# Bank-drain accounting for the QKV and retention value tiles, and preparation of PSUM for the packed sample tile

A Trainium2 kernel in raw Bass, reviewed for correctness before it was run.

## The reference

~~~python
import jax, jax.numpy as jnp
from jax import lax
import numpy as np
D_MODEL = 1024
BATCH = 1
SEQ = 1024
DEPTH = 2
DEC_BATCH = 8
DEC_SEQ = 1
PAST_LEN = 256
PAGE_SIZE = 128
N_MIXERS = 2
N_A_LAYERS = (DEPTH + 1) // 2
N_B_LAYERS = DEPTH // 2
WINDOWS = (128, 512, 2048)
DILATIONS = (1, 4, 16)
N_GROUPS = 3
A_HEADS = 8
A_HEAD_DIM = 64
A_BLOCK = 128
R_HEADS = 4
R_QK_DIM = D_MODEL // R_HEADS
R_V_DIM = 2 * R_QK_DIM
R_CHUNK = 128
FFN_HIDDEN = ((8 * D_MODEL + 3 * 256 - 1) // (3 * 256)) * 256
ROPE_THETA = 10000.0
EPS = 1e-6
kernel_name = "dilated_window_retention_hybrid_step"
def rmsnorm(x, g):
    xf = x.astype(jnp.float32)
    y = xf * lax.rsqrt(jnp.mean(xf * xf, axis=-1, keepdims=True) + EPS)
    return (y * g.astype(jnp.float32)).astype(x.dtype)
def rope(x, pos):
    half = x.shape[-1] // 2
    inv = ROPE_THETA ** (-jnp.arange(half, dtype=jnp.float32) / half)
    ang = pos.astype(jnp.float32)[:, None] * inv[None, :]
    shp = (pos.shape[0],) + (1,) * (x.ndim - 3) + (half,)
    cos = jnp.cos(ang).reshape(shp)
    sin = jnp.sin(ang).reshape(shp)
    xf = x.astype(jnp.float32)
    x1, x2 = xf[..., :half], xf[..., half:]
    return jnp.concatenate([x1 * cos - x2 * sin, x2 * cos + x1 * sin], axis=-1).astype(x.dtype)
def swiglu(h, w_gate, w_up, w_down):
    return (jax.nn.silu(h @ w_gate) * (h @ w_up)) @ w_down
def a_project(h, pos, w_qkv, q_norm, k_norm):
    B, S, _ = h.shape
    p = (h @ w_qkv).reshape(B, S, N_GROUPS, 3, A_HEADS, A_HEAD_DIM)
    q = rmsnorm(p[:, :, :, 0], q_norm[:, None, :])
    k = rmsnorm(p[:, :, :, 1], k_norm[:, None, :])
    q = rope(q, pos) * (A_HEAD_DIM ** -0.5)
    k = rope(k, pos)
    return q, k, p[:, :, :, 2]
def dilated_band_attention(q, k, v, dil, n_rel):
    B, S, H, Dh = q.shape
    L = S // dil
    N = B * dil
    def to_sub(t):
        return t.reshape(B, L, dil, H, Dh).transpose(0, 2, 1, 3, 4).reshape(N, L, H, Dh)
    nb = -(-L // A_BLOCK)
    pad = nb * A_BLOCK - L
    qb = jnp.pad(to_sub(q), ((0, 0), (0, pad), (0, 0), (0, 0))).reshape(N, nb, A_BLOCK, H, Dh)
    def band(t):
        tb = jnp.pad(to_sub(t), ((0, 0), (A_BLOCK, pad), (0, 0), (0, 0))).reshape(N, nb + 1, A_BLOCK, H, Dh)
        return jnp.concatenate([tb[:, :-1], tb[:, 1:]], axis=2)
    kb, vb = band(k), band(v)
    s = jnp.einsum('nbqhd,nbkhd->nbhqk', qb, kb, preferred_element_type=jnp.float32)
    bi = jnp.arange(nb)[:, None, None]
    qi = jnp.arange(A_BLOCK)[None, :, None]
    kj = jnp.arange(2 * A_BLOCK)[None, None, :]
    dist = A_BLOCK + qi - kj
    kpos = bi * A_BLOCK + kj - A_BLOCK
    valid = (dist >= 0) & (dist <= n_rel) & (kpos >= 0)
    s = jnp.where(valid[:, None], s, -jnp.inf)
    m = jnp.max(s, axis=-1)
    p = jnp.exp(s - m[..., None])
    l = jnp.sum(p, axis=-1)
    acc = jnp.einsum('nbhqk,nbkhd->nbqhd', p, vb.astype(jnp.float32))
    def from_sub(t):
        t = t.reshape((N, nb * A_BLOCK) + t.shape[3:])[:, :L]
        tail = t.shape[2:]
        t = t.reshape((B, dil, L) + tail)
        return jnp.swapaxes(t, 1, 2).reshape((B, S) + tail)
    return from_sub(acc), from_sub(jnp.swapaxes(m, 2, 3)), from_sub(jnp.swapaxes(l, 2, 3))
def combine_groups(accs, ms, ls):
    m_all = jnp.stack(ms)
    w = jnp.exp(m_all - jnp.max(m_all, axis=0))
    num = jnp.einsum('gbshd,gbsh->bshd', jnp.stack(accs), w)
    den = jnp.sum(jnp.stack(ls) * w, axis=0)
    return num / den[..., None]
def mixer_a_prompt(h, w_qkv, q_norm, k_norm, w_o):
    B, S, _ = h.shape
    q, k, v = a_project(h, jnp.arange(S), w_qkv, q_norm, k_norm)
    accs, ms, ls, rows = [], [], [], []
    for g in range(N_GROUPS):
        acc, m, l = dilated_band_attention(q[:, :, g], k[:, :, g], v[:, :, g],
                                           DILATIONS[g], WINDOWS[g] // DILATIONS[g])
        accs.append(acc); ms.append(m); ls.append(l)
        keep = min(WINDOWS[g], S)
        rows.append(jnp.stack([k[:, :, g], v[:, :, g]], axis=2)[:, S - keep:])
    o = combine_groups(accs, ms, ls).astype(h.dtype).reshape(B, S, A_HEADS * A_HEAD_DIM)
    return o @ w_o, rows
def mixer_a_sample(h, bufs, w_qkv, q_norm, k_norm, w_o):
    B, T, _ = h.shape
    q, k, v = a_project(h, PAST_LEN + jnp.arange(T), w_qkv, q_norm, k_norm)
    accs, ms, ls, new_bufs = [], [], [], []
    for g in range(N_GROUPS):
        buf = bufs[g]
        Lg = buf.shape[1]
        cat = jnp.concatenate([buf, jnp.stack([k[:, :, g], v[:, :, g]], axis=2).astype(buf.dtype)], axis=1)
        n_rel = WINDOWS[g] // DILATIONS[g]
        ridx = Lg + jnp.arange(T)[:, None] - DILATIONS[g] * jnp.arange(n_rel + 1)[None, :]
        kv = jnp.take(cat, jnp.maximum(ridx, 0), axis=1)
        s = jnp.einsum('bthd,btjhd->bthj', q[:, :, g], kv[:, :, :, 0], preferred_element_type=jnp.float32)
        s = jnp.where((ridx >= 0)[None, :, None, :], s, -jnp.inf)
        m = jnp.max(s, axis=-1)
        p = jnp.exp(s - m[..., None])
        accs.append(jnp.einsum('bthj,btjhd->bthd', p, kv[:, :, :, 1].astype(jnp.float32)))
        ms.append(m); ls.append(jnp.sum(p, axis=-1))
        new_bufs.append(cat[:, T:])
    o = combine_groups(accs, ms, ls).astype(h.dtype).reshape(B, T, A_HEADS * A_HEAD_DIM)
    return o @ w_o, new_bufs
def retention_log_decay():
    return jnp.log1p(-jnp.exp2(-5.0 - jnp.arange(R_HEADS, dtype=jnp.float32)))
def retention_chunk(state, q, k, v, log_decay):
    C = q.shape[2]
    idx = jnp.arange(C, dtype=jnp.float32)
    rel = idx[:, None] - idx[None, :]
    dmask = jnp.where(rel >= 0, jnp.exp(jnp.maximum(rel, 0.0) * log_decay[:, None, None]), 0.0)
    q_decay = jnp.exp((idx + 1.0)[None, :] * log_decay[:, None])
    k_decay = jnp.exp((C - 1.0 - idx)[None, :] * log_decay[:, None])
    inter = jnp.einsum('bhcd,bhde->bhce', q, state) * q_decay[None, :, :, None]
    scores = jnp.einsum('bhid,bhjd->bhij', q, k) * dmask[None]
    o = inter + jnp.einsum('bhij,bhje->bhie', scores, v)
    new_state = state * jnp.exp(C * log_decay)[None, :, None, None] + \
        jnp.einsum('bhjd,bhje->bhde', k * k_decay[None, :, :, None], v)
    return o, new_state
def r_project(h, pos, w_in):
    B, S, _ = h.shape
    p = h @ w_in
    nqk, nv = R_HEADS * R_QK_DIM, R_HEADS * R_V_DIM
    q = p[..., :nqk].reshape(B, S, R_HEADS, R_QK_DIM)
    k = p[..., nqk:2 * nqk].reshape(B, S, R_HEADS, R_QK_DIM)
    v = p[..., 2 * nqk:2 * nqk + nv].reshape(B, S, R_HEADS, R_V_DIM)
    gate = p[..., 2 * nqk + nv:]
    q = rope(q, pos)
    k = rope(k, pos) * (R_QK_DIM ** -0.5)
    return q, k, v, gate
def r_output(o, gate, out_norm, w_o):
    B, S = o.shape[:2]
    y = rmsnorm(o, out_norm).reshape(B, S, R_HEADS * R_V_DIM)
    y = y * jax.nn.silu(gate.astype(jnp.float32))
    return y.astype(gate.dtype) @ w_o
def mixer_b_prompt(h, w_in, out_norm, w_o):
    B, S, _ = h.shape
    q, k, v, gate = r_project(h, jnp.arange(S), w_in)
    lg = retention_log_decay()
    nc = S // R_CHUNK
    def chunks(t):
        return t.astype(jnp.float32).reshape(B, nc, R_CHUNK, R_HEADS, t.shape[-1]).transpose(1, 0, 3, 2, 4)
    def step(state, qkv):
        o, st = retention_chunk(state, qkv[0], qkv[1], qkv[2], lg)
        return st, o
    s0 = jnp.zeros((B, R_HEADS, R_QK_DIM, R_V_DIM), jnp.float32)
    s_final, o = lax.scan(step, s0, (chunks(q), chunks(k), chunks(v)))
    o = o.transpose(1, 0, 3, 2, 4).reshape(B, S, R_HEADS, R_V_DIM)
    return r_output(o, gate, out_norm, w_o), s_final
def mixer_b_sample(h, state, w_in, out_norm, w_o):
    B, T, _ = h.shape
    q, k, v, gate = r_project(h, PAST_LEN + jnp.arange(T), w_in)
    def heads_first(t):
        return t.astype(jnp.float32).transpose(0, 2, 1, 3)
    o, new_state = retention_chunk(state.astype(jnp.float32), heads_first(q), heads_first(k),
                                   heads_first(v), retention_log_decay())
    return r_output(o.transpose(0, 2, 1, 3), gate, out_norm, w_o), new_state
def setup_inputs(seed: int = 0) -> dict:
    key = jax.random.key(seed)
    ks = jax.random.split(key, 24)
    f32 = jnp.float32
    def nrm(k, shape, scale):
        return scale * jax.random.normal(k, shape, f32)
    a_width = A_HEADS * A_HEAD_DIM
    r_in = R_HEADS * (2 * R_QK_DIM + 2 * R_V_DIM)
    return {
        "x_prompt": nrm(ks[0], (BATCH, SEQ, D_MODEL), 1.0),
        "x_sample": nrm(ks[1], (DEC_BATCH, DEC_SEQ, D_MODEL), 1.0),
        "cache_kv_g0": nrm(ks[2], (N_A_LAYERS, DEC_BATCH, min(WINDOWS[0], PAST_LEN), 2, A_HEADS, A_HEAD_DIM), 1.0),
        "cache_kv_g1": nrm(ks[3], (N_A_LAYERS, DEC_BATCH, min(WINDOWS[1], PAST_LEN), 2, A_HEADS, A_HEAD_DIM), 1.0),
        "cache_kv_g2": nrm(ks[4], (N_A_LAYERS, DEC_BATCH, min(WINDOWS[2], PAST_LEN), 2, A_HEADS, A_HEAD_DIM), 1.0),
        "state_retention": nrm(ks[5], (N_B_LAYERS, DEC_BATCH, R_HEADS, R_QK_DIM, R_V_DIM), 1.0),
        "mix_norm": 1.0 + nrm(ks[6], (DEPTH, D_MODEL), 0.1),
        "ffn_norm": 1.0 + nrm(ks[7], (DEPTH, D_MODEL), 0.1),
        "a_w_qkv": nrm(ks[8], (N_A_LAYERS, D_MODEL, N_GROUPS * 3 * a_width), D_MODEL ** -0.5),
        "a_q_norm": 1.0 + nrm(ks[9], (N_A_LAYERS, N_GROUPS, A_HEAD_DIM), 0.1),
        "a_k_norm": 1.0 + nrm(ks[10], (N_A_LAYERS, N_GROUPS, A_HEAD_DIM), 0.1),
        "a_w_o": nrm(ks[11], (N_A_LAYERS, a_width, D_MODEL), a_width ** -0.5),
        "r_w_in": nrm(ks[12], (N_B_LAYERS, D_MODEL, r_in), D_MODEL ** -0.5),
        "r_out_norm": 1.0 + nrm(ks[13], (N_B_LAYERS, R_HEADS, R_V_DIM), 0.1),
        "r_w_o": nrm(ks[14], (N_B_LAYERS, R_HEADS * R_V_DIM, D_MODEL), (R_HEADS * R_V_DIM) ** -0.5),
        "f_w_gate": nrm(ks[15], (DEPTH, D_MODEL, FFN_HIDDEN), D_MODEL ** -0.5),
        "f_w_up": nrm(ks[16], (DEPTH, D_MODEL, FFN_HIDDEN), D_MODEL ** -0.5),
        "f_w_down": nrm(ks[17], (DEPTH, FFN_HIDDEN, D_MODEL), FFN_HIDDEN ** -0.5),
    }
def reference(x_prompt, x_sample, cache_kv_g0, cache_kv_g1, cache_kv_g2, state_retention,
              mix_norm, ffn_norm, a_w_qkv, a_q_norm, a_k_norm, a_w_o,
              r_w_in, r_out_norm, r_w_o, f_w_gate, f_w_up, f_w_down):
    xp, xs = x_prompt, x_sample
    caches = (cache_kv_g0, cache_kv_g1, cache_kv_g2)
    kv_p = [[] for _ in range(N_GROUPS)]
    kv_s = [[] for _ in range(N_GROUPS)]
    ret_p, ret_s = [], []
    for i in range(DEPTH):
        hp = rmsnorm(xp, mix_norm[i])
        hs = rmsnorm(xs, mix_norm[i])
        j = i // N_MIXERS
        if i % N_MIXERS == 0:
            yp, rows = mixer_a_prompt(hp, a_w_qkv[j], a_q_norm[j], a_k_norm[j], a_w_o[j])
            ys, bufs = mixer_a_sample(hs, [c[j] for c in caches], a_w_qkv[j], a_q_norm[j], a_k_norm[j], a_w_o[j])
            for g in range(N_GROUPS):
                kv_p[g].append(rows[g])
                kv_s[g].append(bufs[g])
        else:
            yp, sp = mixer_b_prompt(hp, r_w_in[j], r_out_norm[j], r_w_o[j])
            ys, ss = mixer_b_sample(hs, state_retention[j], r_w_in[j], r_out_norm[j], r_w_o[j])
            ret_p.append(sp)
            ret_s.append(ss)
        xp = xp + yp
        xs = xs + ys
        xp = xp + swiglu(rmsnorm(xp, ffn_norm[i]), f_w_gate[i], f_w_up[i], f_w_down[i])
        xs = xs + swiglu(rmsnorm(xs, ffn_norm[i]), f_w_gate[i], f_w_up[i], f_w_down[i])
    return (xp, xs,
            jnp.stack(kv_p[0]), jnp.stack(kv_s[0]),
            jnp.stack(kv_p[1]), jnp.stack(kv_s[1]),
            jnp.stack(kv_p[2]), jnp.stack(kv_s[2]),
            jnp.stack(ret_p), jnp.stack(ret_s))
_drawn_inputs = setup_inputs
def setup_inputs(seed=0):
    import zlib
    import numpy as np
    out = dict(_drawn_inputs(seed))
    spreads = {}
    factors = {'a_q_norm': 2.956}
    for name, (base, spread) in spreads.items():
        noise = np.random.default_rng([zlib.crc32(name.encode()), seed]).standard_normal(out[name].shape)
        drawn = base * np.exp(spread * noise) if base else spread * noise
        out[name] = __import__('jax').numpy.asarray(drawn.astype(out[name].dtype))
    for name, factor in factors.items():
        out[name] = (out[name] * factor).astype(out[name].dtype)
    return out
~~~

## The kernel before

This version read memory that it had not written, or went out of bounds:

~~~text
RuntimeError: Attempt to read data for psum tensor ps (id: 1) accessed memory that's partially uninitialized
~~~

Parts that the change does not touch are left out, as marked.

~~~python
from contextlib import ExitStack
import concourse.bass as bass
from concourse import mybir
F32 = mybir.dt.float32
F32R = mybir.dt.float32r
ALU = mybir.AluOpType
ACT = mybir.ActivationFunctionType
AX = mybir.AxisListType
P = 128
D = 1024
KC = D // P
NS, NP = 8, 1024
T = NS + NP
TG = 3
TS = T // TG
MT = 1 + NP // P
UW = 2048
HC = UW // KC
G, H, DH = 3, 8, 64
AW = H * DH
RH, RQ, RV = 4, 256, 512
FF = 2816
FG = FF // HC
EPS = 1e-6
NB = 6
SLOTS = 3
CS = 3
RS = 4
QKV_J, WO_J, FFN_J, R1_J, RO_J = 6 * MT, 8 * TG, 12 + 8 * TG, 12 + 2 * MT + 12, 8 * TG
J_QKV = 0
J_WO = J_QKV + G * QKV_J
J_FFN0 = J_WO + WO_J
J_R1 = J_FFN0 + FG * FFN_J
J_RO = J_R1 + RH * R1_J
J_FFN1 = J_RO + RH * RO_J
U_QKV = 0
U_WO = U_QKV + 6 * G
U_FFN0 = U_WO + 3
U_R1 = U_FFN0 + 3 * FG
U_RO = U_R1 + 6 * RH
U_FFN1 = U_RO + 3 * RH
UNITS = U_FFN1 + 3 * FG
AU = G * NP // P
M_ORDER = (1, 2, 0, 3, 4, 5, 6, 7, 8)
PAIRS = 3 * G
TILES = PAIRS * MT
QB, RW = 3, 3
AT_PIECES = [2 if a // 8 == 2 else 1 for a in range(AU)]
AT_PREV = [1 <= a < 8 or 8 <= a < 16 and a % 2 == 1 for a in range(AU)]
QS = 4
HEAD_ORDER = (2, 4, 3, 5, 0, 6, 1, 7)
TURN_ORDER = (1, 2, 0, 3)
EXP_ORDER = (2, 3, 4, 5, 0, 1, 6, 7)
T_ORDER = (1, 2, 0)
C_ORDER = (2, 3, 4, 5, 6, 7, 0, 1)
OUT_TILES = [(0, 1, 2), (3, 4, 5), (6, 7)]
def free(j, i=0, per=0):
    return i * (per // NB) + (j // NB + 1)
def drain(j, i=0, per=0):
    return i * (per // NB) + (j // NB + 2)
def chunk_slot(ch):
# ... lines 62 to 64 left out
def tile_stores(n):
    return 4 if M_ORDER[n % MT] == 0 else 1
def stores_to(n, b):
    return sum(tile_stores(x) for x in range(b, n, QB))
def r_stores_to(n, b):
# ... lines 70 to 75 left out
def trunk(nc, x, w, c, kv_cache, state_in, y, kv_p, kv_s, ret_p, ret_s, scratch):
    qkv_dram, acc_dram, q_dram, k_dram, v_dram, g_dram = scratch
    ctx = ExitStack()
    def sb(name, shape, dt=F32, scope=None):
        return (scope or ctx).enter_context(nc.sbuf_tensor(name, shape, dt))
    def sem(name):
        return ctx.enter_context(nc.semaphore(name))
# ... lines 83 to 118 left out
    B = ExitStack()
# ... lines 120 to 122 left out
    B = ExitStack()
# ... lines 124 to 133 left out
    A = ExitStack()
    hH = sb("hH", [P, KC, T], F32R, A)
    hL = sb("hL", [P, KC, T], F32R, A)
    B = ExitStack()
# ... lines 138 to 143 left out
    A = ExitStack()
    bS = sb("bS", [P, 2, NS, H], scope=A)
    bl = sb("bl", [NS * H, 4], scope=A)
    B = ExitStack()
# ... lines 148 to 167 left out
    B = ExitStack()
# ... lines 169 to 176 left out
    A = ExitStack()
# ... lines 178 to 205 left out
    ps = ctx.enter_context(nc.psum_tensor("ps", [P, 8, 512], F32))
# ... lines 207 to 209 left out
    job_done = sem("job_done")
    drained = [sem(f"drained{b}") for b in range(NB)]
    xr_loaded = [sem(f"xr_loaded{k}") for k in range(3)]
    x_loaded = [sem(f"x_loaded{t}") for t in range(TG)]
    const_loaded = sem("const_loaded")
    table_loaded = sem("table_loaded")
    sq_ready, sq_used, sum_done = sem("sq_ready"), sem("sq_used"), sem("sum_done")
    root_ready, recip_ready = sem("root_ready"), sem("recip_ready")
    h_hi, h_lo = sem("h_hi"), sem("h_lo")
    ms_done, row_sum, e_ready, tok_root, tok_ready = sem("ms_done"), sem("row_sum"), sem("e_ready"), sem("tok_root"), sem("tok_ready")
    head_sq, root_q = sem("head_sq"), sem("root_q")
    rope_step, rope_done = sem("rope_step"), sem("rope_done")
    stored = [sem(f"stored{b}") for b in range(QB)]
    gs_ready, us_ready = sem("gs_ready"), sem("us_ready")
    hid_hi, hid_ready = sem("hid_hi"), sem("hid_ready")
    rrope_step, rrope_done = sem("rrope_step"), sem("rrope_done")
    turned_scaled, gate_ready = sem("turned_scaled"), sem("gate_ready")
    rstored = [sem(f"rstored{b}") for b in range(RW)]
    aqk_loaded = [sem(f"aqk_loaded{b}") for b in range(QS)]
    av_loaded = [sem(f"av_loaded{b}") for b in range(QS)]
    q_turned, k_turned, aq_ready, ak_ready = (sem(n) for n in ("q_turned", "k_turned", "aq_ready", "ak_ready"))
    s_done, s_masked, m_ready, p_ready = sem("s_done"), sem("s_masked"), sem("m_ready"), sem("p_ready")
    p_turned, pt_ready, pt_ready2, pv_done, acc_ready = (sem(n) for n in ("p_turned", "pt_ready", "pt_ready2", "pv_done", "acc_ready"))
    acc_stored = [sem(f"acc_stored{b}") for b in range(2)]
    cb_loaded = [sem(f"cb_loaded{b}") for b in range(CS)]
    c_max, c_step, cm_done, cw_exp, co_ready, co_turned, o_hi, o_lo = (sem(n) for n in ("c_max", "c_step", "cm_done", "cw_exp", "co_ready", "co_turned", "o_hi", "o_lo"))
    b_loaded = [sem(f"b_loaded{b}") for b in range(2)]
    b_prod, b_red = sem("b_prod"), sem("b_red")
    bv_loaded = [sem(f"bv_loaded{b}") for b in range(NS // 2)]
    b_scored, b_turned, b_step, b_exp, b_pturned, b_masked, b_pv, b_diag, b_out = (
        sem(n) for n in ("b_scored", "b_turned", "b_step", "b_exp", "b_pturned", "b_masked", "b_pv",
                         "b_diag", "b_out"))
# ... lines 242 to 257 left out
    def x_final(eng, n, x, k):
# ... lines 259 to 266 left out
        else:
            j += J_RO + (RH - 1) * RO_J
        eng.wait_ge(drained[j % NB], drain(j))
    def tok(t):
        return slice(t * TS, (t + 1) * TS)
# ... lines 272 to 275 left out
    with nc.Block() as block:
        @block.gpsimd
        def _(pool):
# ... lines 279 to 298 left out
            for u in range(3, U_WO + SLOTS):
                pp, part = (u - SLOTS) // 2, (u - SLOTS) % 2
                pool.wait_ge(lo_ready[u % SLOTS], u // SLOTS)
                pool.wait_ge(job_done, 2 * MT * pp + tile_done(M_ORDER.index(0)) - 3 * (1 - part))
                pool.dma_start(raw[:, u % SLOTS, :], w[u]).then_inc(raw_loaded[u % SLOTS], 16)
            mixing = U_WO // SLOTS + 1
# ... lines 305 to 317 left out
            def r1_loads(h, us):
                for u in us:
                    if u in (2, 3):
                        pool.wait_ge(job_done, h * R1_J + (J_R1 + 12 + tile_done(M_ORDER.index(0)) - 3 * (3 - u)))
                    pool.wait_ge(lo_ready[u % SLOTS], h * 2 + (second + u // SLOTS))
                    pool.dma_start(raw[:, u % SLOTS, :], w[bass.ds(h * 6 + (U_R1 + SLOTS + u), 1)].rearrange("a p n -> (a p) n"))\
# ... lines 324 to 343 left out
        def _(sp):
# ... lines 345 to 351 left out
            for r, m in enumerate(M_ORDER):
                if r >= 3:
                    sp.wait_ge(row_sum, r - 2)
                for part in ([slice(32 * j, 32 * j + 32) for j in range(4)] if m == 0 else [slice(0, P)]):
                    rows = slice(0, 32) if m == 0 else slice(tile_columns(m), tile_columns(m) + P)
                    sp.dma_start(xr[part, r % 3, :], c["x_rows"][rows, :]).then_inc(xr_loaded[r % 3], 16)
            qk_tiles = 0
            for n in range(TILES):
# ... lines 360 to 363 left out
                else:
                    sp.wait_ge(drained[n % NB], n // NB + 2)
                dst = qkv_dram[pp // 3, pp % 3, :, :]
                if m == 0:
                    for j in range(4):
                        sp.dma_start(dst[0:NS, j * P:(j + 1) * P], ot[32 * j:32 * j + NS, b, 0:P]).then_inc(stored[b], 16)
                else:
                    sp.dma_start(dst[tile_columns(m):tile_columns(m) + P, :], ot[:, b, :]).then_inc(stored[b], 16)
            sp.wait_ge(job_done, J_WO)
            sp.wait_ge(rope_done, G * 2 * MT)
# ... lines 374 to 383 left out
            def at_load(a, tensors, loaded):
                for s in tensors:
                    for part, src in pieces(qkv_dram[a // 8, s, NS:T, :], a):
                        sp.dma_start(qkv[part, a % QS, s, :], src).then_inc(loaded[a % QS], 16)
            def cache_rows(b, s):
                cols = slice(s * AW, (s + 1) * AW)
# ... lines 390 to 393 left out
            def sample_load(b):
                if b >= 2:
                    sp.wait_ge(b_scored, b - 1)
                for part, tl, src in cache_rows(b, 0):
                    sp.dma_start(bK[part, b % 2, tl, :], src).then_inc(b_loaded[b % 2], 16)
                for part, tl, g in ((slice(0, P), 0, 0), (slice(0, 64), 1, 1), (slice(64, 80), 1, 2)):
                    n = part.stop - part.start
                    sp.dma_start(bQ[part, b % 2, tl, :], qkv_dram[g, 0, b, :].partition_broadcast(n)).then_inc(b_loaded[b % 2], 16)
                sp.dma_start(bQ[80:83, b % 2, 1, :], qkv_dram[:, 0, b, :]).then_inc(b_loaded[b % 2], 16)
            for b in range(QB):
                sp.wait_ge(stored[b], 16 * (stores_to((G - 1) * 3 * MT, b) + 1))
            for a in range(QS):
                at_load(a, (0, 1), aqk_loaded)
                at_load(a, (2,), av_loaded)
            for b in range(QB):
                sp.wait_ge(stored[b], 16 * (stores_to(TILES, b) + 1))
            sample_load(0)
            sample_load(1)
            for a in range(AU):
                sp.wait_ge(acc_ready, a + 1)
                for part, dst in pieces(acc_dram[a // 8], a):
                    sp.dma_start(dst, al[part, a % 2, :, :].rearrange("p h n -> p (h n)")).then_inc(acc_stored[a % 2], 16)
                if 1 <= a and a + QS - 1 < AU:
                    at_load(a + QS - 1, (2,), av_loaded)
# ... lines 418 to 428 left out
            for m in range(NP // P):
# ... lines 430 to 434 left out
                if m >= 1:
                    for b in (range(2) if m == 1 else range(m, m + 1)):
                        for part, tl, src in cache_rows(b, 1):
                            sp.dma_start(bV[part, b, tl, :], src).then_inc(bv_loaded[b // 2], 16)
            for g in range(G):
                sp.dma_start(kv_s[g][:, 0:kv_s[g].shape[1] - 1, :], kv_cache[g][:, 1:, :]).then_inc(copied, 16)
# ... lines 441 to 443 left out
                    sp.dma_start(kv_p[g][:, s, :], qkv_dram[g, 1 + s, T - n:T, :]).then_inc(copied, 16)
                    sp.dma_start(kv_s[g][:, kv_s[g].shape[1] - 1, s * AW:(s + 1) * AW], qkv_dram[g, 1 + s, 0:NS, :]).then_inc(copied, 16)
            sp.wait_ge(job_done, J_FFN0)
            sp.dma_start(cosR[:, :], c["cosR"]).then_inc(table_loaded, 16)
            sp.dma_start(sinR[:, :], c["sinR"]).then_inc(table_loaded, 16)
            def r1_stores(h):
                n = 0
                for dst in (q_dram, k_dram):
                    for t in T_ORDER:
                        sp.wait_ge(rrope_done, h * (2 * TG) + (n + 2))
                        sp.sem_inc(sp_gate, 1)
                        sp.dma_start(dst[bass.ds(h, 1), :, :, tok(t)].rearrange("a p f t -> (a p) f t"),
                                     rw[:, n % RW, :].rearrange("p (f t) -> p f t", f=2)).then_inc(rstored[n % RW], 16)
                        n += 1
                for v, m in enumerate(M_ORDER):
                    sp.wait_ge(drained[v % NB], drain(J_R1 + 12 + v, h, R1_J))
                    sp.sem_inc(sp_gate, 1)
                    head = bass.ds(h, 1)
                    if m == 0:
                        for j in range(4):
                            sp.dma_start(v_dram[head, 0:NS, j * P:(j + 1) * P].rearrange("a t n -> (a t) n"),
                                         rw[32 * j:32 * j + NS, n % RW, 0:P]).then_inc(rstored[n % RW], 16)
                    else:
                        sp.dma_start(v_dram[head, tile_columns(m):tile_columns(m) + P, :].rearrange("a t n -> (a t) n"),
                                     rw[:, n % RW, 0:RV]).then_inc(rstored[n % RW], 16)
                    n += 1
                for u in range(2):
                    for q, t in enumerate(T_ORDER):
                        for f in range(2):
                            sp.wait_ge(gate_ready, h * 12 + (u * 6 + q * 2 + f + 1))
                            sp.sem_inc(sp_gate, 1)
                            sp.dma_start(g_dram[bass.ds(h, 1), :, 2 * u + f, tok(t)].rearrange("a p t -> (a p) t"),
                                         rw[:, n % RW, 0:TS]).then_inc(rstored[n % RW], 16)
                            n += 1
            def chunk_load(h, ch):
# ... lines 479 to 481 left out
                sp.wait_ge(y_lo, h * 8 + (ch + 1))
                sp.sem_inc(sp_gate, 1)
                sp.dma_start(rqT[:, c_, :, :], q_dram[head, :, :, cols].rearrange("a p f t -> (a p) f t")).then_inc(r_loaded[k], 16)
                sp.dma_start(rkT[:, c_, :, :], k_dram[head, :, :, cols].rearrange("a p f t -> (a p) f t")).then_inc(r_loaded[k], 16)
# ... lines 486 to 526 left out
            with sp.Fori(0, RH - 1) as h:
                r1_stores(h)
            sp.wait_ge(job_done, J_R1 + R1_J)
            for b in range(RW):
                sp.wait_ge(rstored[b], 16 * ((RH - 1) * r_stores_to(27, b) + 1))
# ... lines 532 to 541 left out
            for q, t in enumerate(T_ORDER):
                last = J_FFN1 + FG * FFN_J - KC * (TG - 1 - q)
                for jj in range(last - NB, last):
                    sp.wait_ge(drained[jj % NB], drain(jj))
                sp.dma_start(y[:, :, tok(t)], xT[:, :, tok(t)]).then_inc(copied, 16)
            sp.wait_ge(copied, 16 * (G + 4 * G + TG))
# ... lines 548 to 551 left out
        def _(act):
# ... lines 553 to 572 left out
            def row_squares(r):
                act.wait_ge(xr_loaded[r % 3], 16 * (r // 3 + 1 + 3 * (r % 3 == M_ORDER.index(0))))
                act.activation(xr[:, r % 3, :], xr[:, r % 3, :], ACT.Square, accum_out=tokn[:, 3, M_ORDER[r]:M_ORDER[r] + 1]).then_inc(row_sum, 1)
            norm(0, 0)
            cut_hi(1, 0)
# ... lines 578 to 583 left out
            for n in range(TILES):
                pp, m, b = n // MT, M_ORDER[n % MT], n % NB
                if n % MT == 0:
                    cut_hi(2 * pp + 2, 2 * MT * pp)
                if n % MT == 6:
                    cut_hi(2 * pp + 3, 2 * MT * pp + 15)
                if n < MT and n + 3 < MT:
                    row_squares(n + 3)
                heads = 2 if m == 0 else H
# ... lines 593 to 601 left out
                        act.wait_ge(rope_done, qk_tiles - 1)
                    if n < MT:
                        act.wait_ge(e_ready, 2 * (n + 1))
                    if pp % 3 == 0:
                        act.activation(rq[:, k, 0:heads], ss[:, k, 0:heads], ACT.Sqrt, bias=tokn[:, 1, m:m + 1], scale=1.0).then_inc(root_q, 1)
                    else:
                        act.activation(rq[:, k, 0:heads], ss[:, k, 0:heads], ACT.Sqrt, bias=tokn[:, 0, m:m + 1], scale=1.0 / DH).then_inc(root_q, 1)
                    qk_tiles += 1
                else:
                    if n == 2 * MT:
                        act.wait_ge(tok_ready, 1)
                    act.wait_ge(stored[n % QB], 16 * (stores_to(n, n % QB) + 1))
                    act.activation(ot[:, n % QB, 0:heads * DH], ps[:, b, 0:heads * DH], ACT.Copy, scale=tokn[:, 2, m:m + 1]).then_inc(drained[b], 1)
                if n == MT - 1:
                    act.activation(tokn[:, 3, :], tokn[:, 0, :], ACT.Sqrt, scale=1.0 / EPS).then_inc(tok_root, 1)
            def queries(f):
                act.wait_ge(q_turned, f + 1)
                if f:
                    act.wait_ge(s_done, 2 * f)
                act.activation(aq[:, :, :], ps[:, 0, :].rearrange("p (c t) -> p c t", c=4), ACT.Copy).then_inc(aq_ready, 1)
            def exps(f, xs):
                for x in xs:
                    w_ = sc[:, f % 2, x, (0 if AT_PREV[f] else P):2 * P]
                    act.activation(w_, w_, ACT.Exp, bias=al[:, f % 2, x, DH:DH + 1],
                                   accum_out=al[:, f % 2, x, DH + 1:DH + 2]).then_inc(p_ready, 1)
            def turned_odd(a, n):
                q = TURN_ORDER[n]
                act.wait_ge(p_turned, 4 * a + n + 1)
                src = ps[:, 7, :].rearrange("p (x h t) -> p x h t", x=2, h=2)
                if AT_PREV[a]:
                    act.activation(pt[:, 2 * q:2 * q + 2, :, :], src, ACT.Copy).then_inc(pt_ready2, 1)
# ... lines 633 to 672 left out
            def ffn_turn(i, j0, u0, n=None, last=False):
                cut_hi(u0 + 2, j0, i, 3, FFN_J)
                h0 = 6 * FG * (j0 == J_FFN1)
                for p in range(6):
# ... lines 677 to 680 left out
                    if n and p == 4:
                        root(n, 2)
                    act.wait_ge(drained[jg % NB], drain(jg, i, FFN_J))
                    act.activation(gt[:, p % 3, :], gt[:, p % 3, :], ACT.Silu).then_inc(gs_ready, 1)
                if not last:
# ... lines 686 to 692 left out
            def r1_head(h, first):
                def unit_cut(u):
                    cut_hi(U_R1 + u + 2, J_R1 + (0, 6, 12, 12 + 15, 12 + 2 * MT, 18 + 2 * MT)[u], h, 6, R1_J)
                unit_cut(0)
                if first:
                    for x in range(TG):
                        root(2, x)
                    act.wait_ge(ms_done, 1)
                    act.activation(tokn[:, 3, :], ps[:, 6, 0:2 * MT].rearrange("p (m a) -> p m a", a=2)[:, :, 0], ACT.Sqrt, bias=epsb,
                                   scale=1.0 / D).then_inc(tok_root, 1)
                unit_cut(1)
                n = 6
                unit_cut(2)
                for v, m in enumerate(M_ORDER):
                    if v == 6:
                        unit_cut(3)
                    if first and v == 0:
                        act.wait_ge(tok_ready, 2)
                    width = P if m == 0 else RV
                    act.wait_ge(job_done, h * R1_J + (J_R1 + 12 + tile_done(v)))
                    act.wait_ge(rstored[n % RW], r_stored(h, n))
                    act.activation(rw[:, n % RW, 0:width], ps[:, v % NB, 0:width], ACT.Copy, scale=tokn[:, 2, m:m + 1])\
                        .then_inc(drained[v % NB], 1)
                    n += 1
                for b in range(NB):
                    act.sem_inc(drained[b], 1 if b < 3 else 2)
                for u in range(2):
                    unit_cut(4 + u)
                    for q in range(6):
                        jj = 12 + 2 * MT + u * 6 + q
                        act.wait_ge(drained[jj % NB], drain(J_R1 + jj, h, R1_J))
                        act.activation(rw[:, n % RW, 0:TS], rw[:, n % RW, 0:TS], ACT.Silu).then_inc(gate_ready, 1)
                        n += 1
            r1_head(0, True)
            with act.Fori(1, RH) as h:
                r1_head(h, False)
            act.wait_ge(table_loaded, 16 * 8)
            def ro_head(h, last):
                act.wait_ge(head_loaded, h * 64 + 64)
                def y_cut(ch):
                    act.wait_ge(y_ready, h * 8 + (ch + 1))
# ... lines 734 to 779 left out
        def _(pe):
# ... lines 781 to 791 left out
            def bank_free(j, i=0, per=0):
                pe.wait_ge(drained[j % NB], free(j, i, per))
                return j % NB
            def passes(out, lhs, rhs, base=None):
# ... lines 796 to 802 left out
            def unit_ready(u, i=0, per=0):
                pe.wait_ge(lo_ready[u % SLOTS], hi_ready_at(u, i, per))
                return u % SLOTS
            def tile_part(s, part, m, b, xs):
                c0 = tile_columns(m)
                if m == 0:
# ... lines 809 to 839 left out
            for pp in range(PAIRS):
                for a in range(3):
                    for part in range(2):
                        if a == 0:
                            unit_ready(2 * pp + part)
                        for n in range(MT * pp + 3 * a, MT * pp + 3 * a + 3):
                            m, b = M_ORDER[n % MT], n % NB
                            if part == 0:
                                if pp == 0:
                                    pe.wait_ge(h_lo, ((tile_columns(m) + P - 1) // TS + 1) * KC)
                                pe.wait_ge(drained[b], n // NB + 1)
                            tile_part((2 * pp + part) % SLOTS, part, m, b, xs0).then_inc(job_done, 1)
            def turn(f):
                k = f % QS
# ... lines 854 to 903 left out
            for b in range(NB):
                pe.wait_ge(drained[b], drain(J_WO - NB + b))
            turn(0)
            scores(0)
# ... lines 908 to 954 left out
            def ffn_turn(i, j0, u0, n=None, n_next=None):
                s0, s1 = unit_ready(u0, i, 3), (u0 + 1) % SLOTS
                j = j0
                for x, t in enumerate(T_ORDER):
                    for f in range(2):
                        for s in (s0, s1):
                            if j == j0 + 1:
                                unit_ready(u0 + 1, i, 3)
                            tokens_moving(s, f, t, bank_free(j, i, FFN_J), (n * TG + x) * KC if n and f == 0 and s == s0 else None)\
                                .then_inc(job_done, 1)
                            j += 1
                            if n and j == j0 + 4:
                                sums(n, 2)
                s = unit_ready(u0 + 2, i, 3)
                for x, t in enumerate(T_ORDER):
                    pe.wait_ge(hid_ready, i * 6 + (6 * FG * (j0 == J_FFN1) + 2 * x + 2))
                    for d in range(KC):
# ... lines 972 to 975 left out
                        j += 1
                        if n_next and x == 2 and d == 5:
                            sums(n_next, 0)
                if n_next:
                    sums(n_next, 1)
            ffn_turn(0, J_FFN0, U_FFN0, 1)
            with pe.Fori(1, FG - 1) as i:
                ffn_turn(i, J_FFN0, U_FFN0)
            ffn_turn(FG - 1, J_FFN0, U_FFN0, n_next=2)
            def r1_head(h, first):
                jj = 0
                for u in (0, 1, 2, 4, 5):
                    s = unit_ready(U_R1 + u, h, 6)
                    if u == 2:
                        for a in range(3):
                            for part in range(2):
                                if a == 0 and part == 1:
                                    unit_ready(U_R1 + 3, h, 6)
                                for v in range(3 * a, 3 * a + 3):
                                    if part == 0:
                                        bank_free(J_R1 + 12 + v, h, R1_J)
                                    tile_part((U_R1 + 2 + part) % SLOTS, part, M_ORDER[v], v % NB, xs2).then_inc(job_done, 1)
                        jj += 2 * MT
                    else:
                        for x, t in enumerate(T_ORDER):
                            for f in range(2):
                                tokens_moving(s, f, t, bank_free(J_R1 + jj, h, R1_J),
                                              (2 * TG + x) * KC if first and u == 0 and f == 0 else None).then_inc(job_done, 1)
                                jj += 1
                                if first and jj == 4:
                                    sums(2, 2)
                    if first and u == 1:
                        pe.wait_ge(root_ready, sum_index(2, TG - 1) + 1)
                        token_sums()
            r1_head(0, True)
            with pe.Fori(1, RH) as h:
                r1_head(h, False)
            pe.wait_ge(table_loaded, 16 * 8)
            def ro_head(h, last):
                for q in range(NB):
                    pe.wait_ge(drained[q], free(J_RO + q, h, RO_J))
                def keys(ch):
                    k = ch % RS
                    pe.wait_ge(r_loaded[k], h * (64 * 8 // RS) + 64 * (ch // RS + 1))
                    pe.wait_ge(kd_ready, h * 8 + (ch + 1))
                    c_ = chunk_slot(ch)
                    for f in range(2):
# ... lines 1023 to 1086 left out
        def _(dve):
# ... lines 1088 to 1102 left out
            dve.memset(ones[:, :], 1.0)
            for b in range(NB):
                dve.sem_inc(drained[b], 1)
            for b in range(QB):
                dve.sem_inc(stored[b], 16)
            for b in range(RW):
                dve.sem_inc(rstored[b], 16)
            for b in range(RS):
                dve.sem_inc(z_stored[b], 16)
            for s_, n_ in ((acc_stored[0], 16), (acc_stored[1], 16), (y_lo, RS), (zy_lo, 1), (z_read, RS), (kd_ready, 1), (sT_ready, 1), (rrope_done, 1), (zo_ready, 1), (state_stored, 16)):
                dve.sem_inc(s_, n_)
            dve.wait_ge(raw_loaded[0], 16)
            dve.tensor_copy(wH[:, 0, :], raw[:, 0, :]).then_inc(hi_ready[0], 1)
            cut_lo(0)
            dve.wait_ge(x_loaded[0], 32)
            tt(xs0[:, :, :], xT[:, :, 0:NS], gains[:, 0, :].rearrange("p (k a) -> p k a", a=1).broadcast_to([P, KC, NS]), ALU.mult)
            for t in range(TG):
                for k in range(KC):
                    low(0, t, k)
                if t == 0:
                    cut_lo(1)
            dve.wait_ge(const_loaded, 80)
            steps = qk_tiles = 0
            for n in range(TILES):
                pp, m, b = n // MT, M_ORDER[n % MT], n % NB
                if n % MT == 0:
                    cut_lo(2 * pp + 2)
                if n % MT == 6:
                    cut_lo(2 * pp + 3)
                if n < MT:
                    dve.wait_ge(row_sum, n + 1)
# ... lines 1134 to 1145 left out
                for h in range(heads):
                    stt(out=qn[:, h, :], in0=ps[:, b, h * DH:(h + 1) * DH], scalar=ri[:, k, h:h + 1],
                        in1=qkg[:, pp // 3 * 2 + pp % 3, :], op0=ALU.mult, op1=ALU.mult)\
                        .then_inc(drained[b] if h == heads - 1 else rope_step, 1)
                steps += heads
                dve.wait_ge(rope_step, steps)
                dve.wait_ge(drained[b], n // NB + 2)
                tt(qc[:, 0:heads, :], qn[:, 0:heads, :], ropeC[:, m:m + 1, :].broadcast_to([P, heads, DH]), ALU.mult).then_inc(rope_step, 1)
                for a in range(2):
                    tt(qs[:, 0:heads, a * 32:(a + 1) * 32], qn[:, 0:heads, (1 - a) * 32:(2 - a) * 32],
                       ropeS[:, m:m + 1, a * 32:(a + 1) * 32].broadcast_to([P, heads, 32]), ALU.mult).then_inc(rope_step, 1)
                steps += 3
                dve.wait_ge(rope_step, steps)
                dve.wait_ge(stored[n % QB], 16 * (stores_to(n, n % QB) + 1))
                tt(ot[:, n % QB, 0:heads * DH].rearrange("p (h d) -> p h d", h=heads), qc[:, 0:heads, :], qs[:, 0:heads, :], ALU.add)\
                    .then_inc(rope_done, 1)
                qk_tiles += 1
            for b in range(NB):
                dve.sem_inc(drained[b], G * QKV_J // NB - len(range(b, TILES, NB)))
            def keys(f):
                dve.wait_ge(k_turned, f + 1)
                dve.tensor_copy(ak[:, f % 2, :, :], ps[:, 1, :].rearrange("p (c t) -> p c t", c=4)).then_inc(ak_ready, 1)
            def masked(f, half):
                w0 = 0 if AT_PREV[f] else P
                mask = maskD[:, :] if f >= 16 else maskP[:, w0:2 * P]
                dve.wait_ge(s_done, 2 * f + half + 1)
                for q in TURN_ORDER[2 * half:2 * half + 2]:
                    tt(sc[:, f % 2, 2 * q:2 * q + 2, w0:2 * P], ps[:, 2 + q, :].rearrange("p (x w) -> p x w", x=2)[:, :, w0:2 * P],
                       mask.rearrange("p (x w) -> p x w", x=1).broadcast_to([P, 2, 2 * P - w0]), ALU.add).then_inc(s_masked, 1)
            def maxima(f, half):
                k, w0 = f % 2, 0 if AT_PREV[f] else P
                if half == 0:
                    dve.wait_ge(acc_stored[k], 16 + 16 * sum(AT_PIECES[k:f:2]))
                dve.wait_ge(s_masked, 4 * f + 2 * half + 2)
# ... lines 1180 to 1271 left out
            def out_drain(j0, n, i=0, per_j=0):
                x, d = n // KC, n % KC
                t, j = T_ORDER[x], j0 + n
                dve.wait_ge(job_done, i * per_j + (j + 1))
                tt(xT[:, d, tok(t)], ps[:, j % NB, 0:TS], xT[:, d, tok(t)], ALU.add).then_inc(drained[j % NB], 1)
            def last_drains(n, u0, j0):
                for q in range(KC):
# ... lines 1279 to 1306 left out
            def ffn_turn(i, j0, u0, n=None, n_next=None, last=False):
                cut_lo(u0 + 2, i, 3)
                h0 = 6 * FG * (j0 == J_FFN1)
                def hidden(p):
                    t, f = T_ORDER[p // 2], p % 2
                    ju = j0 + 2 * p + 1
                    dve.wait_ge(drained[ju % NB], drain(ju, i, FFN_J))
                    dve.wait_ge(gs_ready, i * 6 + (h0 + p + 1))
                    tt(ur[:, p % 3, :], ur[:, p % 3, :], gt[:, p % 3, :], ALU.mult).then_inc(us_ready, 1)
# ... lines 1316 to 1319 left out
                for p in range(6):
# ... lines 1321 to 1328 left out
                    if p >= 3:
                        dve.wait_ge(hid_ready, i * 6 + (h0 + p - 2))
                    tt(gt[:, p % 3, :], ps[:, jg % NB, 0:TS], rt[:, t, :], ALU.mult).then_inc(drained[jg % NB], 1)
                    dve.wait_ge(job_done, i * FFN_J + (ju + 1))
                    tt(ur[:, p % 3, :], ps[:, ju % NB, 0:TS], rt[:, t, :], ALU.mult).then_inc(drained[ju % NB], 1)
                    if p:
                        hidden(p - 1)
                hidden(5)
                j = j0 + 12
                for x, t in enumerate(T_ORDER):
                    for d in range(KC):
                        if x < 2 and d == 3 and not last:
                            cut_lo(u0 + 3 + x, i, 3)
                        dve.wait_ge(job_done, i * FFN_J + (j + 1))
                        tt(xT[:, d, tok(t)], ps[:, j % NB, 0:TS], xT[:, d, tok(t)], ALU.add).then_inc(drained[j % NB], 1)
                        j += 1
                        if n_next and x:
# ... lines 1346 to 1350 left out
            def r1_head(h, first):
                n = 0
                for u, scale in ((0, 1.0), (1, RQ ** -0.5)):
                    cut_lo(U_R1 + u + 2, h, 6)
                    for x, t in enumerate(T_ORDER):
                        if first and u == 0 and x == 1:
                            tt(xs2[:, :, :], xT[:, :, 0:NS], gains[:, 2, :].rearrange("p (k a) -> p k a", a=1).broadcast_to([P, KC, NS]),
                               ALU.mult)
                            for k in range(KC):
                                low(2, 2, k)
                        if first and u == 0:
                            recip(2, x)
                            dve.wait_ge(table_loaded, 16 * 7)
                            tt(cosR[:, tok(t)], cosR[:, tok(t)], rt[:, t, :], ALU.mult).then_inc(turned_scaled, 1)
                            tt(sinR[:, tok(t)], sinR[:, tok(t)], rt[:, t, :], ALU.mult).then_inc(turned_scaled, 1)
                            dve.wait_ge(turned_scaled, 2 * x + 2)
                        j1 = J_R1 + u * 6 + 2 * x
                        b1, b2 = j1 % NB, (j1 + 1) % NB
                        x1, x2 = ps[:, b1, 0:TS], ps[:, b2, 0:TS]
                        steps = h * (6 * 3) + 3 * n
                        dve.wait_ge(job_done, h * R1_J + (j1 + 2))
                        dve.wait_ge(rrope_done, h * 6 + (n + 1))
                        stt(out=un[:, 0, :], in0=x1, scalar=scale, in1=cosR[:, tok(t)], op0=ALU.mult, op1=ALU.mult).then_inc(rrope_step, 1)
                        stt(out=un[:, 1, :], in0=x2, scalar=scale, in1=sinR[:, tok(t)], op0=ALU.mult, op1=ALU.mult).then_inc(rrope_step, 1)
                        stt(out=un[:, 2, :], in0=x2, scalar=scale, in1=cosR[:, tok(t)], op0=ALU.mult, op1=ALU.mult).then_inc(drained[b2], 1)
                        stt(out=un[:, 3, :], in0=x1, scalar=scale, in1=sinR[:, tok(t)], op0=ALU.mult, op1=ALU.mult).then_inc(drained[b1], 1)
                        dve.wait_ge(rstored[n % RW], r_stored(h, n))
                        dve.wait_ge(rrope_step, steps + 2)
                        tt(rw[:, n % RW, 0:TS], un[:, 0, :], un[:, 1, :], ALU.subtract).then_inc(rrope_step, 1)
                        dve.wait_ge(drained[b2], drain(j1 + 1, h, R1_J))
                        dve.wait_ge(drained[b1], drain(j1, h, R1_J))
                        dve.wait_ge(rrope_step, steps + 3)
                        tt(rw[:, n % RW, TS:2 * TS], un[:, 2, :], un[:, 3, :], ALU.add).then_inc(rrope_done, 1)
                        n += 1
                if first:
                    dve.wait_ge(tok_root, 2)
                    dve.reciprocal(tokn[:, 2, :], tokn[:, 3, :]).then_inc(tok_ready, 1)
                for u in range(2, 6):
                    cut_lo(U_R1 + u + 2, h, 6)
                    if u < 4:
                        continue
                    for q in range(6):
                        jj = 12 + 2 * MT + (u - 4) * 6 + q
                        n = 6 + MT + (u - 4) * 6 + q
                        dve.wait_ge(job_done, h * R1_J + (J_R1 + jj + 1))
                        dve.wait_ge(rstored[n % RW], r_stored(h, n))
                        tt(rw[:, n % RW, 0:TS], ps[:, jj % NB, 0:TS], rt[:, T_ORDER[q // 2], :], ALU.mult).then_inc(drained[jj % NB], 1)
            r1_head(0, True)
            with dve.Fori(1, RH) as h:
                r1_head(h, False)
# ... lines 1401 to 1549 left out
def kernel(x_prompt, x_sample, cache_kv_g0, cache_kv_g1, cache_kv_g2, state_retention,
# ... lines 1551 to 1557 left out
    def given(name, a):
        arrays["in_" + name] = np.ascontiguousarray(a)
        return nc.dram_tensor("in_" + name, a.shape, F32, kind="ExternalInput").ap()
    def result(name, shape):
        return nc.dram_tensor(name, shape, F32, kind="ExternalOutput").ap()
    def kept(name, shape):
        return nc.dram_tensor(name, shape, F32).ap()
# ... lines 1565 to 1598 left out
~~~

## The change

The sample tile packs eight tokens into each 32-partition quadrant but is drained over all 128 partitions, so its PSUM bank is zeroed before first use. Value tiles of the retention projection now signal their own semaphore `v_ready`, which the stores and later matmuls wait on. The `drained` counters are padded to the job count by an engine that has already seen the real drains finish. In QKV that is the scalar engine after all stores. In the retention projection it is the vector engine after the q/k rotations.

~~~diff
--- before.py
+++ after.py
@@ -222,8 +222,9 @@
     stored = [sem(f"stored{b}") for b in range(QB)]
     gs_ready, us_ready = sem("gs_ready"), sem("us_ready")
     hid_hi, hid_ready = sem("hid_hi"), sem("hid_ready")
     rrope_step, rrope_done = sem("rrope_step"), sem("rrope_done")
+    v_ready = sem("v_ready")
     turned_scaled, gate_ready = sem("turned_scaled"), sem("gate_ready")
     rstored = [sem(f"rstored{b}") for b in range(RW)]
     aqk_loaded = [sem(f"aqk_loaded{b}") for b in range(QS)]
     av_loaded = [sem(f"av_loaded{b}") for b in range(QS)]
@@ -455,9 +456,9 @@
                         sp.dma_start(dst[bass.ds(h, 1), :, :, tok(t)].rearrange("a p f t -> (a p) f t"),
                                      rw[:, n % RW, :].rearrange("p (f t) -> p f t", f=2)).then_inc(rstored[n % RW], 16)
                         n += 1
                 for v, m in enumerate(M_ORDER):
-                    sp.wait_ge(drained[v % NB], drain(J_R1 + 12 + v, h, R1_J))
+                    sp.wait_ge(v_ready, h * MT + (v + 1))
                     sp.sem_inc(sp_gate, 1)
                     head = bass.ds(h, 1)
                     if m == 0:
                         for j in range(4):
@@ -613,8 +614,12 @@
                     act.wait_ge(stored[n % QB], 16 * (stores_to(n, n % QB) + 1))
                     act.activation(ot[:, n % QB, 0:heads * DH], ps[:, b, 0:heads * DH], ACT.Copy, scale=tokn[:, 2, m:m + 1]).then_inc(drained[b], 1)
                 if n == MT - 1:
                     act.activation(tokn[:, 3, :], tokn[:, 0, :], ACT.Sqrt, scale=1.0 / EPS).then_inc(tok_root, 1)
+            for b in range(QB):
+                act.wait_ge(stored[b], 16 * (stores_to(TILES, b) + 1))
+            for b in range(NB):
+                act.sem_inc(drained[b], G * QKV_J // NB - len(range(b, TILES, NB)))
             def queries(f):
                 act.wait_ge(q_turned, f + 1)
                 if f:
                     act.wait_ge(s_done, 2 * f)
@@ -711,12 +716,10 @@
                     width = P if m == 0 else RV
                     act.wait_ge(job_done, h * R1_J + (J_R1 + 12 + tile_done(v)))
                     act.wait_ge(rstored[n % RW], r_stored(h, n))
                     act.activation(rw[:, n % RW, 0:width], ps[:, v % NB, 0:width], ACT.Copy, scale=tokn[:, 2, m:m + 1])\
-                        .then_inc(drained[v % NB], 1)
+                        .then_inc(v_ready, 1)
                     n += 1
-                for b in range(NB):
-                    act.sem_inc(drained[b], 1 if b < 3 else 2)
                 for u in range(2):
                     unit_cut(4 + u)
                     for q in range(6):
                         jj = 12 + 2 * MT + u * 6 + q
@@ -991,20 +994,26 @@
                             for part in range(2):
                                 if a == 0 and part == 1:
                                     unit_ready(U_R1 + 3, h, 6)
                                 for v in range(3 * a, 3 * a + 3):
-                                    if part == 0:
+                                    if part == 0 and v < NB:
                                         bank_free(J_R1 + 12 + v, h, R1_J)
+                                    if part == 0 and v >= NB:
+                                        pe.wait_ge(v_ready, h * MT + (v - NB + 1))
                                     tile_part((U_R1 + 2 + part) % SLOTS, part, M_ORDER[v], v % NB, xs2).then_inc(job_done, 1)
                         jj += 2 * MT
                     else:
+                        if u == 4:
+                            pe.wait_ge(v_ready, h * MT + (MT - 2))
                         for x, t in enumerate(T_ORDER):
                             for f in range(2):
                                 tokens_moving(s, f, t, bank_free(J_R1 + jj, h, R1_J),
                                               (2 * TG + x) * KC if first and u == 0 and f == 0 else None).then_inc(job_done, 1)
                                 jj += 1
                                 if first and jj == 4:
                                     sums(2, 2)
+                                if u == 4 and x == 0:
+                                    pe.wait_ge(v_ready, h * MT + (MT - 1 + f))
                     if first and u == 1:
                         pe.wait_ge(root_ready, sum_index(2, TG - 1) + 1)
                         token_sums()
             r1_head(0, True)
@@ -1114,8 +1123,9 @@
             dve.wait_ge(raw_loaded[0], 16)
             dve.tensor_copy(wH[:, 0, :], raw[:, 0, :]).then_inc(hi_ready[0], 1)
             cut_lo(0)
             dve.wait_ge(x_loaded[0], 32)
+            dve.memset(ps[:, M_ORDER.index(0), 0:P], 0.0)
             tt(xs0[:, :, :], xT[:, :, 0:NS], gains[:, 0, :].rearrange("p (k a) -> p k a", a=1).broadcast_to([P, KC, NS]), ALU.mult)
             for t in range(TG):
                 for k in range(KC):
                     low(0, t, k)
@@ -1159,10 +1169,8 @@
                 dve.wait_ge(stored[n % QB], 16 * (stores_to(n, n % QB) + 1))
                 tt(ot[:, n % QB, 0:heads * DH].rearrange("p (h d) -> p h d", h=heads), qc[:, 0:heads, :], qs[:, 0:heads, :], ALU.add)\
                     .then_inc(rope_done, 1)
                 qk_tiles += 1
-            for b in range(NB):
-                dve.sem_inc(drained[b], G * QKV_J // NB - len(range(b, TILES, NB)))
             def keys(f):
                 dve.wait_ge(k_turned, f + 1)
                 dve.tensor_copy(ak[:, f % 2, :, :], ps[:, 1, :].rearrange("p (c t) -> p c t", c=4)).then_inc(ak_ready, 1)
             def masked(f, half):
@@ -1381,8 +1389,10 @@
                         dve.wait_ge(drained[b1], drain(j1, h, R1_J))
                         dve.wait_ge(rrope_step, steps + 3)
                         tt(rw[:, n % RW, TS:2 * TS], un[:, 2, :], un[:, 3, :], ALU.add).then_inc(rrope_done, 1)
                         n += 1
+                for b in range(NB):
+                    dve.sem_inc(drained[b], 3)
                 if first:
                     dve.wait_ge(tok_root, 2)
                     dve.reciprocal(tokn[:, 2, :], tokn[:, 3, :]).then_inc(tok_ready, 1)
                 for u in range(2, 6):
~~~

## The check

The check is the build for the chip, then a run in the instruction-level simulator with its race detector on. The run must end, and the outputs must be finite and agree with the reference within bounds. The ways it can end:

A. it passes
B. a data race: two accesses to the same memory (SBUF, PSUM or DRAM) that nothing orders, a PSUM bank conflict among them
C. a semaphore race: a wait that different increments can meet, or an increment or clear that is not ordered with a wait and can change what the wait sees
D. deadlock or hang: instructions wait on each other for ever, whether the build finds the cycle, the simulator stops, or the run times out
E. NaN or inf turns up in an output or on the way
F. wrong values: finite, but they differ from the reference by more than the check allows
G. a read of memory that was never written or still holds another tile's data, or an access out of bounds
H. the build refuses the kernel: no space, an operand or instruction that the hardware rules do not allow, or a check of the builder such as low-precision accumulation
I. the chip stops the program with an error

## The review, before the run

**Uninitialised read.** Tile m=0 writes only rows 32j..32j+7, yet its drains read `ps[:, b, 0:heads * DH]`, which is 128 columns over all 128 partitions.
- It sits at n = 9·pp+2, so it alternates between banks 2 and 5. Bank 2 at n=2 is a first use. Bank 5 is first used by n=5, a full 128×512 tile, before n=11 packs m=0 there.
- The new memset of `ps[:, M_ORDER.index(0), 0:P]` covers bank 2, columns 0..127, which is exactly the gap.
- A first matmul clears written-bits but not data (PSUM page of the Trainium skill), so the zeros survive in the unwritten rows.
- Those rows stay finite. `xr` holds 32 real rows per quadrant, so the root's bias is positive.
- In R1, bank 2 already holds full-height q/k projection output.

**Ordering of the memset.** It carries no increment, and `drained[2]` is already 1 before it runs. What holds PE back is `pe.wait_ge(h_lo, ...)` with value 8 for m=0. Those increments come from `low(0, 0, k)`, later in the DVE queue. The `xs0` write next to it has no increment either and relies on the same in-order completion. DVE and ACT reads follow through `job_done`.

**QKV padding.** 81 tiles over 6 banks give 14 drains for banks 0..2 and 13 for banks 3..5. The pads are 13 and 14, so every bank ends at 1+27=28. PE's `drain(J_WO - NB + b)` is also 28.
- ACT pads only after `stored[b]` reaches its final count: 27, 27 and 54 stores plus the initial one.
- Each store follows either a `drained` wait or `rope_done`, and DVE waits on `drained` before `rope_done`. Every earlier wait and increment on `drained` therefore precedes the pad. An early pad can no longer satisfy SP's wait for a value tile.
- There is no cycle: SP needs nothing from ACT after the last value drain.

**R1 counts.** `drained[b]` enters head h at 98+7h. Two q/k drains make 100, the DVE pad makes 103, and two gate drains make 105, which is the next head's 98+7.
- Value tiles v<6 wait for 100. Gate jobs 30..35 wait for 103. ACT's Silu waits for 104 and then 105.
- After four heads the value is 126, equal to `free(J_RO)`.
- DVE has waited on `drained[b1]` and `drained[b2]` for all six rotations before `dve.sem_inc(drained[b], 3)`. The pad cannot overtake a drain. In R1 only DVE now increments these semaphores.

**Bank reuse around the value tiles.** The pad means 103 no longer implies that the values were read, so `v_ready` must cover this.
- v=6,7,8 wait for h·9+1,2,3, the drains of v=0,1,2 in the same banks.
- Gate job 30 (bank 0) waits for h·9+7, which covers v=6.
- Job 31 (bank 1) follows a wait for 8, and job 32 (bank 2) a wait for 9. Both waits sit right after the preceding job.
- Banks 3..5 need only 4..6, already implied.

**Stores.** SP waits `v_ready >= h * MT + (v + 1)`, matching ACT's nine increments per head. Reuse of `rw` still goes through `rstored`.

**Deadlock.** ACT's cut at v=6 needs job 27, the end of part 0 for v=6..8. Those tiles need only v_ready 1..3, already posted. DVE pads before waiting for `tok_root`, and ACT posts that before its value loop. One more semaphore is no problem.

**Build and numerics.** A vector fp32 memset into PSUM is legal. The arithmetic of real rows is unchanged.

**Least trust.** The memset, because it has no increment of its own and covers one bank. Beyond it, the previous run stopped on a PSUM read, most plausibly the third tile, so the packed layout may be unexercised from there on. Part of that code is not shown, including `token_sums` and the attention phases. No fault was found in the lines that are shown.

Chances: A 0.62, B 0.08, C 0.09, D 0.04, E 0.02, F 0.06, G 0.07, H 0.01, I 0.01

Forecast: A.

## The result

The version passed the check. It also gave the right result on a Trainium2 chip.

## Why

No run with a part of the change left out is shown. The pass shows that all the edits work together. What each edit does is read from the code.

**The sample tile's PSUM rows.** The earlier version stopped on a read of `ps` that was partly uninitialised; the message names no instruction. The only edit that writes PSUM is `dve.memset(ps[:, M_ORDER.index(0), 0:P], 0.0)`; every other edit declares, adds or moves semaphore increments and waits.
- `M_ORDER.index(0)` is 2, so tile n=2 lands in bank 2, and two heads make 128 columns, which is the width of the memset.
- Later sample tiles sit at n = 9·pp+2 and alternate between banks 5 and 2. Bank 5 has held the full-size tile n=5 before n=11.
- A memset of another bank, or of fewer columns, would leave part of the first drain unwritten.

**The memset before the matmul.** It posts nothing. PE's first pass waits on `h_lo`, and the smallest value that wait can take is KC = 8. The `low` calls stand behind the memset in the vector queue. The race detector accepted this. Had the memset been placed behind those calls, that wait would not have covered it.

**Padding of `drained` in QKV.** Banks 0..2 take 14 drains and banks 3..5 take 13 of the 81 tiles. The pads of 13 and 14 bring each bank to 28, which equals `drain(J_WO - NB + b)`.
- The last nine tiles, n=72..80, are value tiles drained by the scalar engine. The old pad stood in the vector program behind the last q/k tile, n=71.
- The store of n=78 waits for 15 on bank 0. With the old pad that value could be met before the scalar drain of n=78 (not run).
- The new pad stands behind `act.wait_ge(stored[b], 16 * (stores_to(TILES, b) + 1))`, so SP has passed all those waits before it.

**The retention heads.** `drained` enters head h at 98+7h and rises by two q/k drains, a pad of three and two gate drains, which is exactly R1_J/NB = 7. After four heads it is 126, which is `free(J_RO)`.
- The vector engine pads only after it has itself waited on `drained[b1]` and `drained[b2]` for every rotation. In the printed code of the retention projection (`r1_head`) it is now the only engine that raises these counters.

**Banks of the value tiles.** Reaching 103 no longer says that the scalar engine has read the bank, so `v_ready` carries that fact.
- Tiles v=6, 7, 8 wait for 1, 2, 3.
- Gate jobs 30, 31 and 32 come behind waits for 7, 8 and 9, the drains of v=6, 7 and 8 in banks 0, 1 and 2.
- Without the waits at `u == 4`, `bank_free` alone would be met by the pad, and PE could write a bank still being read (not run).

**Stores.** SP waits on `v_ready`, which only the scalar engine raises, nine times a head.

**Not settled.** The earlier run stopped on the uninitialised read, so it does not show whether the old pads were faulty. The printed error also does not say which drain read the unwritten rows.

## On a chip

Here the chip run was right too, so nothing is open for the run made. What a chip run adds in general is the stale data and written-bits that PSUM carries over from earlier kernels, and engine overlaps at real timing, which raise a collision error when two engines meet in one bank and quadrant. The carry-over and the collision error are stated on the PSUM page of the Trainium skill.

## The review in hindsight

The forecast was right. The step that decided it was splitting the old meaning of `drained` in two. The review noted that "103 no longer implies that the values were read", then matched each reuse of a value bank to a `v_ready` wait by number. The QKV sums to 28 and the check that the pad follows all stores closed the semaphore risk in the same way.

The memset was left as the least trusted place because it posts nothing and covers one bank. The review argued from queue order to `h_lo`, and the race detector agreed. That argument leans on vector instructions completing in order, which the review stated but did not tie to a source.

The remaining caution, that code behind the earlier stop had perhaps never run, was sound. It belonged in the chances and did not change the letter.

## What to carry to other kernels

When one counter stands for drains by two engines and is also padded to a total, check that no pad can meet a wait meant for a real drain. If a drain moves to its own semaphore, list every later writer of that bank and every reader of the drained data, and check that each comes behind a wait on the new semaphore that is high enough. When a tile fills only some rows of a PSUM bank but is read over all of them, find the first use of each bank it lands in and check that something wrote the remaining rows through the same tensor and that this write is ordered before the matmul; a first matmul clears written-bits and not data, so those rows keep what they held.
